# A change to a kernel

A Trainium2 kernel in Tile. Each change is traced through the code before it is run; then its result is given, and at the end why.

## The inputs

From the reference program:

~~~python
D_MODEL = 1024
BATCH = 1
SEQ = 256
DEPTH = 4
CHUNK = 64
N_MIXERS = 3
N_A = (DEPTH + 2) // 3
N_B = (DEPTH + 1) // 3
N_C = DEPTH // 3
D_FF = 2816
EPS = 1e-6
NEG_INF = -1e30
HEADS_A = 16
HEAD_DIM_A = D_MODEL // HEADS_A
LEFT_CHUNKS = 8
BAND = (LEFT_CHUNKS + 1) * CHUNK
REL_CLIP = 128
GMLP_CHUNK = 128
D_GATE = D_MODEL
GMLP_GROUPS = 8
GMLP_GROUP_DIM = D_GATE // GMLP_GROUPS
HEADS_C = 8
HEAD_DIM_C = D_MODEL // (2 * HEADS_C)
Q_BLOCK = 128
kernel_name = 'hybrid_streaming_interleaved_block'
_drawn_inputs = setup_inputs
def setup_inputs(seed: int = 0) -> dict:
    key = jax.random.key(seed)
    ks = jax.random.split(key, 20)
    def nrm(k, shape, scale):
        return jax.random.normal(k, shape, jnp.float32) * scale
    D = D_MODEL
    return {
        'x': nrm(ks[0], (BATCH, SEQ, D), 1.0),
        'norm_g': 1.0 + nrm(ks[1], (DEPTH, 6, D), 0.05),
        'ff1_w_in': nrm(ks[2], (DEPTH, D, 2 * D_FF), D ** -0.5),
        'ff1_w_out': nrm(ks[3], (DEPTH, D_FF, D), D_FF ** -0.5),
        'ff2_w_in': nrm(ks[4], (DEPTH, D, 2 * D_FF), D ** -0.5),
        'ff2_w_out': nrm(ks[5], (DEPTH, D_FF, D), D_FF ** -0.5),
        'a_w_qkv': nrm(ks[6], (N_A, D, 3 * D), D ** -0.5),
        'a_rel_bias': nrm(ks[7], (N_A, HEADS_A, 2 * REL_CLIP + 1), 0.5),
        'a_w_o': nrm(ks[8], (N_A, D, D), D ** -0.5),
        'b_w_in': nrm(ks[9], (N_B, D, 2 * D_GATE), D ** -0.5),
        'b_ln_g': 1.0 + nrm(ks[10], (N_B, D_GATE), 0.05),
        'b_ln_b': nrm(ks[11], (N_B, D_GATE), 0.05),
        'b_w_s': nrm(ks[12], (N_B, GMLP_GROUPS, GMLP_CHUNK, GMLP_CHUNK), GMLP_CHUNK ** -0.5),
        'b_b_s': 1.0 + nrm(ks[13], (N_B, GMLP_GROUPS, GMLP_CHUNK), 0.1),
        'b_w_o': nrm(ks[14], (N_B, D_GATE, D), D_GATE ** -0.5),
        'c_w_qkv': nrm(ks[15], (N_C, D, 3 * D), D ** -0.5),
        'c_lambda': nrm(ks[16], (N_C, 4, HEAD_DIM_C), 0.1),
        'c_subln_g': 1.0 + nrm(ks[17], (N_C, 2 * HEAD_DIM_C), 0.05),
        'c_w_o': nrm(ks[18], (N_C, D, D), D ** -0.5),
    }
def setup_inputs(seed=0):
    import zlib
    import numpy as np
    out = dict(_drawn_inputs(seed))
    spreads = {}
    factors = {'b_ln_g': 3.789, 'b_ln_b': 3.65}
    for name, (base, spread) in spreads.items():
        noise = np.random.default_rng([zlib.crc32(name.encode()), seed]).standard_normal(out[name].shape)
        drawn = base * np.exp(spread * noise) if base else spread * noise
        out[name] = jnp.asarray(drawn.astype(out[name].dtype))
    for name, factor in factors.items():
        out[name] = (out[name] * factor).astype(out[name].dtype)
    return out
~~~

## The kernel

This version passes the check below. Parts that the changes do not touch are left out, as marked.

~~~python
import math
from contextlib import ExitStack
import concourse.bass as bass
import concourse.tile as tile
from concourse import mybir
from concourse._compat import with_exitstack
from concourse.masks import make_identity
F32 = mybir.dt.float32
BF16 = mybir.dt.bfloat16
F32R = mybir.dt.float32r
AF = mybir.ActivationFunctionType
ALU = mybir.AluOpType
AX = mybir.AxisListType
P = 128
D = 1024
S = 256
DEPTH = 4
KD = D // P
DFF = 2816
NJ = DFF // P
# ... lines 21 to 27 left out
PIECE = 1024
SLOTS = 8
MASKED = -1e30
FAR = 1e32
WARM = 19
PUMP = 2
def _order(ks):
    steps = [(k, low) for k in ks for low in (False, True)]
    for i in range(1, len(steps) - 1, 2):
        steps[i], steps[i + 1] = steps[i + 1], steps[i]
    return steps
# ... lines 39 to 44 stand in the diff
def encoder_trunk_kernel(
    ctx: ExitStack,
    tc: tile.TileContext,
    x_t: bass.AP,
    gains: bass.AP,
    w: bass.AP,
    a_bias: bass.AP,
    b_ln_g: bass.AP,
    b_ln_b: bass.AP,
    b_ws: bass.AP,
    b_bs: bass.AP,
# ... lines 56 to 58 left out
):
    nc = tc.nc
    const = ctx.enter_context(tc.tile_pool(name="const", bufs=1))
    wpool = ctx.enter_context(tc.tile_pool(name="wpool", bufs=3))
    act = ctx.enter_context(tc.tile_pool(name="act", bufs=1))
    tmp = ctx.enter_context(tc.tile_pool(name="tmp", bufs=2))
    small = ctx.enter_context(tc.tile_pool(name="small", bufs=2))
    pp = ctx.enter_context(tc.tile_pool(name="pp", bufs=3, space=bass.MemoryType.PSUM))
    pst = ctx.enter_context(tc.tile_pool(name="pst", bufs=2, space=bass.MemoryType.PSUM))
# ... lines 68 to 70 left out
    class Stream:
        def __init__(self):
            self.pieces = {}
            self.raws = []
            self.now = 0
            self.split_next = 0
            self.allowed = SLOTS
            self.held = True
            self.pending = None
        def load(self):
            c = len(self.raws)
            raw = wpool.tile([P, WC], F32, tag="raw", name="w_raw")
            self.raws.append(raw)
            if c > 1:
                nc.sync.dma_start(raw, w[c])
        def split(self):
            i = self.split_next
            self.split_next += 1
            while len(self.raws) <= i // 2:
                self.load()
            raw = self.raws[i // 2][:, (i % 2) * PIECE:(i % 2 + 1) * PIECE]
            hi = wpool.tile([P, PIECE], F32R, tag="hi", name="w_hi", bufs=SLOTS)
            lo = wpool.tile([P, PIECE], F32R, tag="lo", name="w_lo", bufs=SLOTS)
            if i == 0:
                for a in range(0, PIECE, PIECE // 2):
                    self.high(raw, hi, slice(a, a + PIECE // 2))
                    self.low(raw, hi, lo, slice(a, a + PIECE // 2))
# ... lines 98 to 104 left out
        def high(self, raw, hi, cols):
            nc.scalar.copy(hi[:, cols], raw[:, cols])
        def low(self, raw, hi, lo, cols):
            nc.vector.tensor_tensor(lo[:, cols], raw[:, cols], hi[:, cols].bitcast(F32), op=ALU.subtract)
        def settle(self):
            if self.pending:
                self.low(*self.pending)
                self.pending = None
        def pump(self, most=None):
            while not self.held and self.split_next < min(self.allowed, 2 * w.shape[0]) and most != 0:
                self.split()
                most = most and most - 1
        def peek(self, ahead=0):
            if self.now + ahead == self.split_next - 1:
                self.settle()
            return self.pieces[self.now + ahead]
        def done(self, n=1, most=None):
            for _ in range(n):
                del self.pieces[self.now]
                self.now += 1
                self.allowed += 1
            self.pump(most)
        def hold(self):
            self.settle()
            self.held = True
        def resume(self, most):
            self.held = False
            self.pump(most)
    W = Stream()
# ... lines 134 to 140 left out
    turn = [False]
    def product2(o, wh, wl, x, ks, at, start, stop):
        turn[0] = not turn[0]
        for low in (False, True) if turn[0] else (True, False):
            for i, k in enumerate(ks):
                nc.tensor.matmul(
                    o[:, 0:S] if low else o, (wl if low else wh)[:, at + i, :], x(k)[:, 0, :] if low else x(k),
                    start=(start and i == 0 and low != turn[0]), stop=(stop and k == ks[-1] and low == turn[0]),
                    skip_group_check=True,
                )
    def pair():
        return pp.tile([P, 2, 512], F32, tag="pp", name="pp_t")
    def bank():
        return pst.tile([P, 512], F32, tag="pst", name="pst_t")
    xr = act.tile([P, KD, S], F32, tag="xr", name="xr")
    g_sb = const.tile([P, DEPTH, 6, KD], F32, name="g_sb")
    nc.scalar.dma_start(g_sb, gains)
    W.load()
    def load_x(a, b):
        nc.sync.dma_start(xr[:, a:b, :], x_t[:, a:b, :])
    def load_w(c, a, b):
        nc.sync.dma_start(W.raws[c][:, a:b], w[c][:, a:b])
# ... lines 163 to 168 left out
    W.load()
# ... lines 170 to 176 left out
    ones = const.tile([P, 2], F32, name="ones")
    nc.vector.memset(ones, 1.0)
    eps_t = const.tile([P, 1], F32, name="eps_t")
    nc.vector.memset(eps_t, EPS)
    eps2_t = const.tile([P, 1], F32, name="eps2_t")
    nc.vector.memset(eps2_t, EPS * EPS)
    for i in (1, 5):
        nc.vector.tensor_scalar_mul(g_sb[:, :, i, :], g_sb[:, :, i, :], 0.5)
    class Warm:
        def __init__(self):
            self.ps = pair()
# ... lines 188 to 191 left out
    def column_sums(ps, sq, first, last):
        for h in range(2):
            nc.tensor.matmul(
                ps[:, h:h + 1], sq[:, h * P:(h + 1) * P], ones[:, 0:1],
                start=(first and h == 0), stop=(last and h == 1), skip_group_check=True,
            )
    def inv_sqrt(src, bias, n, scale):
        sd = small.tile([P, n], F32, tag=f"sd{n}", name="sd")
        nc.scalar.activation(sd, src, AF.Sqrt, bias=bias, scale=scale)
        r = small.tile([P, n], F32, tag=f"rs{n}", name="rs")
        nc.vector.reciprocal(r, sd)
        return r
    def spread(col, ps):
        nc.tensor.matmul(ps, col.broadcast_to([P, P]), ident, start=True, stop=True)
    def spread2(r):
        ps = bank()
# ... lines 208 to 213 stand in the diff
            self.h, self.l = self.x[:, :, 0, :], self.x[:, :, 1, :]
            acc = tmp.tile([P, 2, S], F32, tag="sqacc", name="sqacc", bufs=1)
            self.acc, self.squares = acc, 0
# ... lines 217 to 222 stand in the diff
                    update.multiply(a, b)
                    update.add(a, b)
                    self.high(gain, a, b)
                    if b - a > 1:
                        for x in behind:
                            self.low(gain, *x)
                        behind = []
                    behind.append((a, b))
                    if a == 0:
                        self.square(6)
                self.low(gain, a, b)
                W.resume(1)
                W.settle()
                for a in (4, 0, 2):
                    self.square(a)
# ... lines 238 to 243 stand in the diff
        def begin(self, gain):
            for k in range(KD):
                self.high(gain, k, k + 1)
                self.low(gain, k, k + 1)
                if k == 0:
                    W.split()
            for i in range(3):
                W.split()
                W.settle()
# ... lines 253 to 261 stand in the diff
            self.squares += 1
            if self.squares == 1:
                return
            if self.squares > 2:
# ... lines 266 to 275 stand in the diff
            ps = bank()
            column_sums(ps, self.acc[:, 0, :], True, True)
            self.tok = inv_sqrt(ps[:, 0:2], eps_t, 2, 1.0 / D)
            nc.scalar.preload_act_table(func)
        def sums_spread(self, func):
            ps = bank()[:, 0:S]
            nc.tensor.matmul(ps, ones[:, 0:1].broadcast_to([P, P]), self.acc[:, 0, :], start=True, stop=True)
            self.bc = tmp.tile([P, S], F32, tag="rbc", name="rbc", bufs=1)
            nc.scalar.activation(self.bc, ps, AF.Sqrt, bias=eps_t, scale=1.0 / D)
            nc.scalar.preload_act_table(func)
            nc.vector.reciprocal(self.bc, self.bc)
        def spread(self):
            ps = spread2(self.tok)
            self.bc = tmp.tile([P, S], F32, tag="rbc", name="rbc", bufs=1)
            nc.scalar.copy(self.bc, ps)
    class Branch:
        def __init__(self, gain, n=None, ahead=None):
            self.gain, self.n, self.ahead, self.yg = gain, n, ahead, None
        def joined(self, d, o):
            if d == 0:
                self.yg = act.tile([P, KD, S], F32, tag="yg", name="yg")
            share = tmp.tile([P, 2, S], F32, tag="upd", name="share")[:, 0, :]
            nc.scalar.copy(share, o[:, S:2 * S])
            nc.vector.tensor_tensor(self.yg[:, d, :], o[:, 0:S], share, op=ALU.add)
            self.tile_done(d, self.yg[:, d, :])
        def tile_done(self, d, ps):
            if d == 0:
                self.acc = tmp.tile([P, S], F32, tag="ysq", name="ysq", bufs=1)
                if not self.yg:
                    self.yg = act.tile([P, KD, S], F32, tag="yg", name="yg")
            sq = tmp.tile([P, S], F32, tag="sq1", name="sq1") if d > 0 else self.acc
            nc.scalar.activation(sq, ps, AF.Square)
            nc.scalar.activation(self.yg[:, d, :], ps, AF.Copy, scale=self.gain[:, d:d + 1])
            if d == KD - 1:
                self.ss = bank()
                column_sums(self.ss, self.acc, True, False)
                self.fill = self.ahead or Warm()
                if self.ahead:
                    self.ahead.begin()
                self.fill(2)
                column_sums(self.ss, sq, False, True)
            elif d > 0:
                nc.vector.tensor_tensor(self.acc, self.acc, sq, op=ALU.add)
            elif self.n:
# ... lines 320 to 325 stand in the diff
            fb = spread2(f)
# ... lines 327 to 335 stand in the diff
            nc.vector.scalar_tensor_tensor(
                dst[:, 1, :], src, scale, dst[:, 0, :].bitcast(F32), op0=ALU.mult, op1=ALU.subtract
            )
        def x_parts(self, i):
            if 0 <= i < len(self.ks):
                d = self.ks[i]
                if i % 2 == 0:
                    tag = {"tag": "qk"} if i < 4 else {"tag": "sqacc", "bufs": 1}
                    self.xs = tmp.tile([P, 2 if i < 4 else 1, 2, S], F32R, name="ahead", **tag)
                self.x[d] = self.xs[:, i % 2]
                self.parts(self.x[d], xr[:, d, :], self.gain[:, d:d + 1])
        def tile_done(self, d, yg):
            for k in YLATE.get(d, ()) if self.late else (d,):
                if k in self.ks:
                    tag = {"tag": "hf", "bufs": 3} if self.ks.index(k) < 3 else {"tag": "gs"}
                    self.y[k] = tmp.tile([P, 2, S], F32R, name="ahead", **tag)
                    self.parts(self.y[k], yg[:, k, :], self.gain[:, k:k + 1])
        def begin(self):
# ... lines 354 to 363 stand in the diff
                        self.todo.append((o, w_, x, first, last and o is self.share))
# ... lines 365 to 397 stand in the diff
        n = math.prod(shape)
        return t[:, 0:n].rearrange("p (a b) -> p a b", a=shape[0]) if len(shape) > 1 else t[:, 0:n]
    def pairs(tag, n):
        return act.tile([P, LARGE[tag]], F32R, tag=tag, name=tag)[:, 0:2 * n * S].rearrange("p (k m s) -> p k m s", k=n, m=2)
    def blocks(piece):
        return [part.rearrange("p (k c) -> p k c", k=KD) for part in piece]
    def project_pair(n, together, between=lambda piece: None, finish=lambda ps: None, most=2, warm=None):
        if together:
            ps = n.ahead.ps
            ws = [blocks(W.peek(i)) for i in range(4)]
            for k, low in JOIN:
                for i in range(4):
                    if i == 0 and k in n.ahead.ks:
                        continue
                    o = ps[:, i // 2, i % 2 * S:(i % 2 + 1) * S]
                    for part in ws[i][:1] if low else ws[i]:
                        nc.tensor.matmul(
                            o, part[:, k, :], n.x[:, k, int(low), :],
                            start=((k, low) == JOIN[0] and i == 2 and part is ws[i][0]), stop=((k, low) == JOIN[-1]),
                            skip_group_check=True,
                        )
            n.ahead.join()
            W.done(4, 2)
        else:
            ps = pair()
            for i in range(4):
                wh, wl = blocks(W.peek())
                o = ps[:, i // 2, i % 2 * S:(i % 2 + 1) * S]
                passes = ((wh, 0), (wh, 1), (wl, 0))
                if i == 0:
                    order = [(k, m) for k in range(KD) for m in range(3)]
                else:
                    order = [(k, m) for m in range(3) for k in range(KD)]
                for at, (k, m) in enumerate(order):
                    part, low = passes[m]
                    nc.tensor.matmul(o, part[:, k, :], n.x[:, k, low, :], start=(at == 0), stop=(at == 3 * KD - 1))
# ... lines 434 to 438 left out
                W.done(1, most)
        return ps
    def project_apart(n, between, finish, most=2):
        for i in range(4):
            if i % 2 == 0:
                ps = pair()
            wh, wl = blocks(W.peek())
            product2(ps[:, i % 2, :], wh, wl, lambda k: n.x[:, k], range(KD), 0, True, True)
# ... lines 447 to 449 left out
            W.done(1, most)
    def ffn(l, which, update, ahead):
        n = Normed(update, g_sb[:, l, 4 * which, :])
        hs = [(a, pairs(tag, n)) for tag, a, n in (("l1", 16, 6), ("l0", 12, 4), ("h1", 8, 4), ("h0", 0, 8))]
        def hidden(k, n=1):
            a, t = next((a, t) for a, t in hs if k >= a)
            return t[:, k - a:k - a + n]
        first = l == 0 and which == 0
        steps = []
        def step():
            if steps:
                steps.pop(0)()
        def gate(jp, gates, ups):
            gs = tmp.tile([P, 2, S], F32, tag="gs", name="gs")
            nc.vector.tensor_tensor(gs, gates, n.bc.unsqueeze(1).broadcast_to([P, 2, S]), op=ALU.mult)
            nc.scalar.activation(gs, gs, AF.Silu)
            hf = tmp.tile([P, 2, S], F32, tag="hf", name="hf", bufs=3)
            h = hidden(2 * jp, 2)
            hh, hl = h[:, :, 0, :], h[:, :, 1, :]
            def high():
                nc.vector.tensor_tensor(hf, ups, gs, op=ALU.mult)
                nc.scalar.copy(hh, hf)
            steps.extend((high, lambda: nc.vector.tensor_tensor(hl, hf, hh.bitcast(F32), op=ALU.subtract)))
# ... lines 473 to 482 left out
        def finish(jp):
            def at(e, ps):
                if e == 0:
                    at.t = tmp.tile([P, 2, 2, S], F32, tag="qk", name="gu")
                share = tmp.tile([P, 2, S], F32, tag="upd", name="share")
                nc.scalar.copy(share, ps[:, :, S:2 * S])
                nc.vector.tensor_tensor(at.t[:, e], ps[:, :, 0:S], share, op=ALU.add)
                if e == 1:
                    while steps:
                        step()
                    gate(jp, at.t[:, :, 0, :], at.t[:, :, 1, :])
            return at
        for jp in range(NJ // 2):
            if jp == 0:
                held = project_pair(n, not first, **(dict(most=1, warm=Warm()) if first else {}))
# ... lines 498 to 506 stand in the diff
            while k < NJ:
                wh, wl = blocks(W.peek())
                ks = range(k, min(k + KD - b, NJ))
                k += len(ks)
                (product2 if apart else product)(
                    o if apart else o[:, 0:S], wh, wl, lambda i: hidden(i)[:, 0], ks, b, ks[0] == 0, k == NJ
                )
                b += len(ks)
                if b == KD:
                    if d == KD - 1 and k == NJ:
                        W.hold()
                    step()
                    W.done()
                    b = 0
            if apart:
                br.joined(d, o)
            else:
# ... lines 524 to 529 stand in the diff
        ws = [blocks(W.peek(e)) for e in range(4)]
        os = [ps[:, e, 0:S] for ps in (pair(), pair()) for e in range(2)]
        for k, low in ORDER:
            if not low:
                between(k)
            x = parts(k)
            for (wh, wl), o in zip(ws, os):
                for part in (wh,) if low else (wh, wl):
                    nc.tensor.matmul(
                        o, part[:, k, :], x[:, int(low), :], start=(k == 0 and part is wh and not low),
                        stop=(k == KD - 1 and low), skip_group_check=True,
                    )
            if low and k >= PUMP:
                W.pump(1)
        W.settle()
        for d in range(4):
            br.tile_done(d, os[d])
        W.done(4, 1)
        for d in range(4, KD):
            o = pair()[:, 0, 0:S]
            wh, wl = blocks(W.peek())
            product(o, wh, wl, parts, range(KD), 0, True, True)
            if d == KD - 1:
                W.hold()
                W.done()
            br.tile_done(d, o)
            if d < KD - 1:
                W.done(1, 1)
        return br.finish()
    def joined(early, outs):
        def parts(k, n=None):
            x = (early if k < 4 else outs)[0]
            return x[:, k % 4] if n is None else [x[:, k % 4:k % 4 + n, m, :] for m in range(2)]
# ... lines 563 to 597 stand in the diff
        nc.vector.tensor_tensor(
            qk, ps.rearrange("p e (u t) -> p (e u) t", u=2), n.bc.unsqueeze(1).broadcast_to([P, 4, S]), op=ALU.mult
        )
        return qk
    def scores(q, k):
        sc = pair()
        for n, (qt, kt) in enumerate(BLOCKS):
            for m in range(2):
                rows = slice(m * 64, (m + 1) * 64)
                nc.tensor.matmul(
                    sc[:, m, n * P:(n + 1) * P], q[rows, qt * P:(qt + 1) * P], k[rows, kt * P:(kt + 1) * P],
# ... lines 609 to 611 left out
    def soft_exp(s, scale):
# ... lines 613 to 615 left out
        if scale != 1.0:
            nc.vector.tensor_scalar_mul(nm, nm, scale)
        sums = small.tile([P, 2, 2], F32, tag="sums", name="sums")
        e = tmp.tile([P, 2, 3 * P], F32, tag="hf", name="ex", bufs=3)
        for m in range(2):
            for qt, cols in ((0, slice(0, P)), (1, slice(P, 3 * P))):
                nc.scalar.activation(
                    e[:, m, cols], s[:, m, cols], AF.Exp, bias=nm[:, m, qt:qt + 1], scale=scale,
                    accum_out=sums[:, m, qt:qt + 1],
                )
        return e, sums
    def inverse(sums):
        r = small.tile([P, 2, 2], F32, tag="rsum", name="rsum")
        nc.vector.reciprocal(r, sums)
        return r
    def transpose_probs(p, dst):
        ps = bank()
        for blk, at in ((0, 0), (2, 1), (1, 2)):
# ... lines 634 to 641 stand in the diff
            if j == 0:
                n.sums(AF.Exp)
                v_done(0, ps_v)
            if j == 1:
                n.spread()
            if j == 2:
                prepare()
        def finish(t):
            probs[t] = pending.pop(t)()
        def quarter(i, j):
            if j == 0:
                sc.extend(scores(qk[i][:, 2 * e, :], qk[i][:, 2 * e + 1, :]) for e in range(2))
            if j in (1, 2) and i > 0:
                transposes(2 * i - 3 + j, probs.pop(2 * i - 3 + j))
            if j in (0, 1):
                pending[2 * i + j] = softmax(2 * i + j, sc.pop(0))
# ... lines 658 to 664 left out
        last = KD // 2 - 1
        for i in range(last):
            project_pair(n, False, lambda j: quarter(i, j), scaled(i + 1))
        def late(j):
            if j == 0:
                sc.extend(scores(qk[last][:, 2 * e, :], qk[last][:, 2 * e + 1, :]) for e in range(2))
            if j < 2:
                transposes(2 * last - 2 + j, probs.pop(2 * last - 2 + j))
            if j == 0:
                for t in (2 * last, 2 * last + 1):
                    pending[t] = softmax(t, sc.pop(0))
            mix(j)
            if j == 0:
                W.settle()
            if j == 1:
                finish(2 * last)
            if j == 3:
                finish(2 * last + 1)
        wide.done = lambda: v_done(1, wide.ps)
        wide.run(late, 0, soon)
        def rest(e):
            transposes(2 * last + e, probs.pop(2 * last + e))
        return rest
    def mixer_a(l, i, update):
        n = Normed(update, g_sb[:, l, 2, :])
        ahead = Ahead(g_sb[:, l, 4, :], late=True)
# ... lines 691 to 694 left out
        t = act.tile([P, 2, 3 * P], F32, tag="yg", name="pt")
# ... lines 696 to 705 left out
            s = tmp.tile([P, 2, 3 * P], F32, tag="gs", name="s")
# ... lines 707 to 725 left out
        def v_done(c, ps):
            for t in range(2):
                nc.scalar.activation(v[:, t, c * 512:(c + 1) * 512], ps[:, t, :], AF.Copy, scale=n.tok[:, t:t + 1])
        early, outs = [], []
        def apply(tp):
            ps = pair()
            for e in range(2):
                for m in range(2):
                    h = 2 * (tp + e) + m
                    rows, cols = slice(m * 64, (m + 1) * 64), slice(h * 64, (h + 1) * 64)
                    nc.tensor.matmul(ps[rows, e, 0:S], v[:, 0, cols], pt[h][:, 0:S], start=True, stop=False)
                    nc.tensor.matmul(ps[rows, e, P:S], v[:, 1, cols], pt[h][:, S:3 * P], start=False, stop=True)
            return ps[:, :, 0:S]
        parts = joined(early, outs)
        def split(tp, src):
            oh, ol = parts(tp, 2)
            nc.scalar.copy(oh, src)
            nc.vector.tensor_tensor(ol, src, oh.bitcast(F32), op=ALU.subtract)
        def mix(j):
            if j == 0:
                early.append(pairs("l0", 4))
            if j in (0, 2):
                split(j, apply(j))
        def between(k):
            ahead.x_parts(k)
            if k == 0:
                outs.append(act.tile([P, KD, 2, S], F32R, tag="xp", name="op")[:, 0:4])
            if k == 1:
                late(0)
            if k == 2:
                late(1)
# ... lines 757 to 761 left out
        late = attention(n, softmax, transposes, v_done, mix)
        return project_out(parts, l, between, ahead)
    def mixer_b(l, i, update):
        n = Normed(update, g_sb[:, l, 2, :])
        ahead = Ahead(g_sb[:, l, 4, :], late=True)
        v = large("l0", (2, D))
        mb = large("l1", (4, D))
        lng, lnb = mb[:, 0, :], mb[:, 1, :]
        bs, ws = [mb[:, a, :].rearrange("p (g t) -> p g t", g=KD) for a in (2, 3)]
        nc.scalar.dma_start(ws, b_ws[i])
        nc.scalar.dma_start(lng, b_ln_g[i].unsqueeze(0).broadcast_to([P, D]))
        nc.scalar.dma_start(lnb, b_ln_b[i].unsqueeze(0).broadcast_to([P, D]))
        nc.scalar.dma_start(mb[:, 2, :], b_bs[i].unsqueeze(0).broadcast_to([P, D]))
        nc.gpsimd.affine_select(
            ws, ws, pattern=[[0, KD], [1, P]], compare_op=ALU.is_ge, fill=0.0, base=0, channel_multiplier=-1
        )
        st = small.tile([P, 2, 2, 6], F32, tag="bnst", name="bnst", bufs=1)
        mv = small.tile([P, 2, 2], F32, tag="mv", name="mv", bufs=1)
        def v_done(c, ps):
# ... lines 781 to 788 stand in the diff
        def between(q):
            if q == 0:
                n.sums(AF.Gelu)
                W.settle()
            if q == 1:
                v_done(0, ps_v)
            if q == 2:
                n.spread()
        wide.done = lambda: v_done(1, wide.ps)
        wide.run(between, 1)
        for t in range(2):
            nc.vector.bn_aggr(mv[:, t, :], st[:, t, :, :])
        r = inv_sqrt(mv[:, :, 1], eps_t, 2, 1.0)
        nc.scalar.preload_act_table(AF.Gelu)
        us = act.tile([P, KD, S], F32, tag="yg", name="us")
# ... lines 804 to 806 left out
        def split(jp):
            js = slice(2 * jp, 2 * jp + 2)
            nc.vector.tensor_tensor(y[:, js, :], y[:, js, :], us[:, js, :], op=ALU.mult)
            nc.scalar.copy(oh[:, js, :], y[:, js, :])
            nc.vector.tensor_tensor(ol[:, js, :], y[:, js, :], oh[:, js, :].bitcast(F32), op=ALU.subtract)
        def normalise(t):
            for scalar, op0, tensor, op1 in (
                (mv[:, t, 0:1], ALU.subtract, lng, ALU.mult), (r[:, t:t + 1], ALU.mult, lnb, ALU.add)
            ):
                nc.vector.scalar_tensor_tensor(v[:, t, :], v[:, t, :], scalar, tensor, op0=op0, op1=op1)
        def mix(jp):
            ps = pair()
            for e in range(2):
                g = 2 * jp + e
                for t in range(2):
                    nc.tensor.matmul(
                        ps[:, e, t * P:(t + 1) * P], v[:, t, g * P:(g + 1) * P], ws[:, g, :], start=True, stop=True
                    )
            for e in range(2):
                g = 2 * jp + e
                nc.vector.tensor_tensor(
                    y[:, g, :].rearrange("p (n t) -> p n t", n=2), ps[:, e, 0:S].rearrange("p (n t) -> p n t", n=2),
                    bs[:, g:g + 1, :].broadcast_to([P, 2, P]), op=ALU.add,
                )
        W.settle()
        for t in range(2):
            normalise(t)
        for jp in range(KD // 2):
            ps = pair()
            for e in range(2):
                wh, wl = blocks(W.peek())
                product(ps[:, e, 0:S], wh, wl, lambda k: n.x[:, k], range(KD), 0, True, True)
                if e == 1:
                    u = us[:, 2 * jp:2 * jp + 2, :]
                    nc.vector.tensor_tensor(u, ps[:, :, 0:S], n.bc.unsqueeze(1).broadcast_to([P, 2, S]), op=ALU.mult)
# ... lines 842 to 858 left out
    def mixer_c(l, i, update):
        n = Normed(update, g_sb[:, l, 2, :])
        ahead = Ahead(g_sb[:, l, 4, :], late=True)
# ... lines 862 to 892 left out
            s = tmp.tile([P, 2, 3 * P], F32, tag="gs", name="s")
# ... lines 894 to 916 left out
        def apply(g):
            ps = pair()[:, :, 0:2 * P]
            for t in range(2):
                for e in range(2):
                    cols = slice((2 * g + e) * P, (2 * g + e + 1) * P)
# ... lines 922 to 925 left out
            sq = tmp.tile([P, 2, 2 * P], F32, tag="upd", name="sqo")
# ... lines 927 to 930 left out
        def summed(g):
            cols = slice(4 * g, 4 * g + 4)
            nc.vector.reduce_sum(ss[:, cols], squares[g][0].rearrange("p t (e c) -> p (t e) c", e=2), axis=AX.X)
            eps = eps_s.rearrange("p g t e -> p (g t e)")
            nc.vector.tensor_tensor(ss[:, cols], ss[:, cols], eps[:, cols], op=ALU.add)
        def normed(g):
            r = inv_sqrt(ss[:, 4 * g:4 * g + 4], 0.0, 4, 1.0 / P)
            r = r.rearrange("p (t e) -> p t e", t=2).unsqueeze(3).broadcast_to([P, 2, 2, P])
            src, og = [x.rearrange("p t (e c) -> p t e c", e=2) for x in (squares[g][1], o[:, g])]
            nc.vector.tensor_tensor(og, src, r, op=ALU.mult)
        squares = {}
        parts = joined(early, outs)
        def split(g):
            ps = bank()
# ... lines 945 to 949 left out
            nc.scalar.activation(oh, ps, AF.Copy, scale=sub_g)
            nc.vector.scalar_tensor_tensor(ol, ps, sub_g, oh.bitcast(F32), op0=ALU.mult, op1=ALU.subtract)
# ... lines 952 to 962 left out
        def between(k):
            ahead.x_parts(k)
            if k == 0:
                outs.append(act.tile([P, KD, 2, S], F32R, tag="xp", name="op")[:, 0:4])
            if k == 1:
                late(0)
                apply(2)
                split(1)
            if k == 2:
                late(1)
                summed(2)
                normed(2)
            if k == 3:
                apply(3)
                summed(3)
                split(2)
                normed(3)
            if k == 5:
                split(3)
        ss = small.tile([P, 16], F32, tag="sso", name="sso", bufs=1)
        late = attention(n, softmax, transposes, v_done, mix, prepare, lambda: split(0))
        return project_out(parts, l, between, ahead)
# ... lines 985 to 991 stand in the diff
    for a in range(0, KD, 2):
        if a + 2 < KD:
            update.multiply(a + 2, a + 4)
        update.add(a, a + 2)
        nc.sync.dma_start(out[:, a:a + 2, :], xr[:, a:a + 2, :])
def _lay_out(i):
    import numpy as np
    def rows(a):
        return np.ascontiguousarray(a)
    def narrow(w):
        return w.reshape(KD, P, KD // 2, 2, P).transpose(2, 1, 3, 0, 4).reshape(-1, P, WC)
    def wide(w):
# ... lines 1004 to 1006 left out
    def deep(w):
        return w.reshape(NJ, P, KD, P).transpose(2, 0, 1, 3).reshape(-1, 16, P, P).transpose(0, 2, 1, 3).reshape(-1, P, WC)
    def attn(w):
        v = wide(w[:, 2 * D:])
        return [v[:2], two(w[:, :2 * D], KD), v[2:]]
    parts = []
    for l in range(DEPTH):
        j = l // 3
        parts += [two(i["ff1_w_in"][l], NJ), deep(i["ff1_w_out"][l])]
        if l % 3 == 0:
            parts += attn(i["a_w_qkv"][j]) + [narrow(i["a_w_o"][j])]
        elif l % 3 == 1:
            parts += [wide(i["b_w_in"][j][:, D:]), narrow(i["b_w_in"][j][:, :D]), narrow(i["b_w_o"][j])]
        else:
            parts += attn(i["c_w_qkv"][j]) + [narrow(i["c_w_o"][j])]
        parts += [two(i["ff2_w_in"][l], NJ), deep(i["ff2_w_out"][l])]
# ... lines 1023 to 1025 left out
    return {
# ... lines 1027 to 1033 left out
        "b_bs": rows(i["b_b_s"].reshape(-1, D)),
# ... lines 1035 to 1037 left out
def kernel(**inputs):
# ... lines 1039 to 1044 left out
    for name, a in laid.items():
        arrays[f"in_{name}"] = a
        args.append(nc.dram_tensor(f"in_{name}", a.shape, mybir.dt.from_np(a.dtype), kind="ExternalInput").ap())
    args.append(nc.dram_tensor("out_y", (P, KD, S), F32, kind="ExternalOutput").ap())
# ... lines 1049 to 1053 left out
~~~

## The check

Each version is built for the chip and then run in the instruction-level simulator with its race detector on. The run must end, and the outputs must be finite and agree with the reference within bounds. A version can fail by a data race, a semaphore race, a deadlock, NaN or inf, wrong values, a read of memory that it has not written, or a refusal by the build. The simulator fills memory that was never written with NaN and refuses most reads of bytes that still belong to an earlier tile. Tile gives a tile its slot at its first write; tiles of one tag take their slots in the order in which the code first writes them, while other ready work may be reordered; a deadlock over slots is found when the kernel is built.

## Change 1, to the kernel above

~~~diff
--- before.py
+++ after.py
@@ -39,6 +39,7 @@
 ORDER = _order(range(KD))
 PARTS = ((6, 7), (7, 8), (4, 6), (0, 2), (2, 4))
 YLATE = {4: (0, 1), 5: (2, 3)}
+HALF_PARTS = ((0, 1), (1, 4), (4, 8))
 JOIN = _order([k for a, b in PARTS for k in range(a, b)])
 DUMMY = [2, 1, 1] + [1, 0, 0] * 3 + [0] * 12
 @with_exitstack
@@ -208,6 +209,8 @@
         for h in range(2):
             spread(r[:, h:h + 1], ps[:, h * P:(h + 1) * P])
         return ps[:, 0:S]
+    def tokens(t):
+        return slice(0, S) if t is None else slice(t * P, (t + 1) * P)
     class Normed:
         def __init__(self, update, gain):
             self.x = act.tile([P, KD, 2, S], F32R, tag="xp", name="xp")
@@ -217,6 +220,8 @@
             self.ahead = update and update.ahead
             if update is None:
                 self.begin(gain)
+            elif update.halved:
+                self.halves(update, gain)
             else:
                 behind = []
                 for a, b in PARTS:
@@ -238,6 +243,38 @@
                 self.total()
                 self.ahead.scale(update)
             W.resume(0)
+        def halves(self, up, gain):
+            self.wide = Wide(self)
+            br = up.br
+            for a, b in HALF_PARTS:
+                up.multiply(a, b, 0)
+                up.add(a, b, 0)
+                if a < 4:
+                    self.high(gain, a, b, 0)
+            br.half_sum(1)
+            self.high(gain, 4, 5, 0)
+            self.low(gain, 0, 2, 0)
+            br.half_square(1)
+            self.high(gain, 5, 6, 0)
+            self.low(gain, 2, 4, 0)
+            self.wide.half(0, 0, 15)
+            br.half_factor(1)
+            self.high(gain, 6, KD, 0)
+            self.low(gain, 4, KD, 0)
+            self.wide.half(0, 15, 19)
+            br.half_spread(1)
+            self.wide.half(0, 19, 24)
+            for a, b in HALF_PARTS:
+                up.multiply(a, b, 1)
+                up.add(a, b, 1)
+                self.high(gain, a, b, 1)
+            self.low(gain, 0, KD, 1)
+            W.resume(1)
+            W.settle()
+            for a in (0, 2, 4, 6):
+                self.square(a)
+            self.total()
+            W.pump(1)
         def total(self):
             nc.vector.tensor_tensor(self.acc, self.acc, self.sq, op=ALU.add)
             nc.vector.tensor_tensor(self.acc[:, 0, :], self.acc[:, 0, :], self.acc[:, 1, :], op=ALU.add)
@@ -253,9 +290,10 @@
                 for a in ((0, 2, 4), (6,), ())[i]:
                     self.square(a)
             self.total()
-        def high(self, gain, a, b):
+        def high(self, gain, a, b, t=None):
+            cols = tokens(t)
             for k in range(a, b):
-                nc.scalar.activation(self.h[:, k, :], xr[:, k, :], AF.Copy, scale=gain[:, k:k + 1])
+                nc.scalar.activation(self.h[:, k, cols], xr[:, k, cols], AF.Copy, scale=gain[:, k:k + 1])
         def square(self, a):
             if not self.squares:
                 nc.scalar.activation(self.acc, xr[:, a:a + 2, :], AF.Square)
@@ -266,10 +304,11 @@
                 nc.vector.tensor_tensor(self.acc, self.acc, self.sq, op=ALU.add)
             self.sq = tmp.tile([P, 2, S], F32, tag="sq2", name="sq2")
             nc.scalar.activation(self.sq, xr[:, a:a + 2, :], AF.Square)
-        def low(self, gain, a, b):
+        def low(self, gain, a, b, t=None):
+            cols = tokens(t)
             for k in range(a, b):
                 nc.vector.scalar_tensor_tensor(
-                    self.l[:, k, :], xr[:, k, :], gain[:, k:k + 1], self.h[:, k, :].bitcast(F32),
+                    self.l[:, k, cols], xr[:, k, cols], gain[:, k:k + 1], self.h[:, k, cols].bitcast(F32),
                     op0=ALU.mult, op1=ALU.subtract,
                 )
         def sums(self, func):
@@ -320,6 +359,46 @@
                 nc.vector.scalar_tensor_tensor(self.acc, self.n.acc[:, 0, :], EPS, sq, op0=ALU.mult, op1=ALU.add)
             if self.ahead:
                 self.ahead.tile_done(d, self.yg)
+        def last_halves(self, blocks):
+            self.o = pair()
+            self.fs, self.fbs = {}, {}
+            for t in range(2):
+                todo = []
+                cols = tokens(t)
+                for run in blocks:
+                    turn[0] = not turn[0]
+                    for low in (False, True) if turn[0] else (True, False):
+                        todo += [(low, wl if low else wh, x) for wh, wl, x in run]
+                for i, (low, w_, x) in enumerate(todo):
+                    nc.tensor.matmul(
+                        self.o[:, t, 0:P] if low else self.o[:, t, 0:2 * P], w_, x[:, 0, cols] if low else x[:, :, cols],
+                        start=(i == 0), stop=(i == len(todo) - 1), skip_group_check=True,
+                    )
+                    if t == 1 and i == 19:
+                        self.half_factor(0)
+                    if t == 1 and i == 29:
+                        self.half_spread(0)
+                if t == 0:
+                    self.half_sum(0)
+                    self.half_square(0)
+            return Update(self.yg, None, None, None, self)
+        def half_sum(self, t):
+            share = tmp.tile([P, 2, S], F32, tag="upd", name="share")[:, 0, 0:P]
+            nc.scalar.copy(share, self.o[:, t, P:2 * P])
+            nc.vector.tensor_tensor(self.yg[:, KD - 1, tokens(t)], self.o[:, t, 0:P], share, op=ALU.add)
+        def half_square(self, t):
+            y, acc = self.yg[:, KD - 1, tokens(t)], self.acc[:, tokens(t)]
+            sq = tmp.tile([P, S], F32, tag="sq1", name="sq1")[:, 0:P]
+            nc.scalar.activation(sq, y, AF.Square)
+            nc.scalar.activation(y, y, AF.Copy, scale=self.gain[:, KD - 1:KD])
+            nc.vector.tensor_tensor(acc, acc, sq, op=ALU.add)
+        def half_factor(self, t):
+            ss = bank()[:, 0:1]
+            nc.tensor.matmul(ss, self.acc[:, tokens(t)], ones[:, 0:1], start=True, stop=True)
+            self.fs[t] = inv_sqrt(ss, eps2_t if self.n else eps_t, 1, 1.0 / D)
+        def half_spread(self, t):
+            self.fbs[t] = bank()[:, 0:P]
+            spread(self.fs[t], self.fbs[t])
         def finish(self):
             f = inv_sqrt(self.ss[:, 0:2], eps2_t if self.n else eps_t, 2, 1.0 / D)
             self.fill(6)
@@ -327,9 +406,9 @@
             self.fill(36 if self.ahead else 12)
             return Update(self.yg, f, fb, self.ahead)
     class Ahead:
-        def __init__(self, gain, wide=False, late=False):
-            self.gain, self.wide, self.late = gain, wide, late
-            self.ks = (2, 3) if wide else (0, 1, 2, 3)
+        def __init__(self, gain, late=False):
+            self.gain, self.late = gain, late
+            self.ks = (0, 1, 2, 3)
             self.x, self.y, self.todo = {}, {}, []
         def parts(self, dst, src, scale):
             nc.scalar.activation(dst[:, 0, :], src, AF.Copy, scale=scale)
@@ -354,10 +433,7 @@
             self.ps, self.share = pair(), bank()
             for o, xs in ((self.ps[:, 0, :], self.x), (self.share, self.y)):
                 for k in self.ks:
-                    if self.wide:
-                        wh, wl = [part.rearrange("p (k c) -> p k c", k=2)[:, k % 2, :] for part in W.peek(k // 2)]
-                    else:
-                        wh, wl = [part[:, k, :] for part in blocks(W.peek())]
+                    wh, wl = [part[:, k, :] for part in blocks(W.peek())]
                     for m, (w_, h) in enumerate(((wh, 0), (wl, 0), (wh, 1))):
                         x = xs[k][:, h, :]
                         first, last = (k, m) == (self.ks[0], 0), (k, m) == (self.ks[-1], 2)
@@ -365,33 +441,31 @@
         def __call__(self, n):
             while self.todo and n > 0:
                 o, w_, x, first, last = self.todo.pop(0)
-                if self.wide:
-                    nc.tensor.matmul(o, x[:, 0:P], w_, start=first, stop=last, skip_group_check=True)
-                else:
-                    nc.tensor.matmul(o[:, 0:S], w_, x, start=first, stop=last, skip_group_check=True)
-                n -= 2 if self.wide else 1
+                nc.tensor.matmul(o[:, 0:S], w_, x, start=first, stop=last, skip_group_check=True)
+                n -= 1
         def scale(self, update):
-            if self.wide:
-                self.fy = tmp.tile([P, 512], F32, tag="hf", bufs=3, name="fy")
-                nc.scalar.activation(self.fy, self.share, AF.Copy, scale=update.f[:, 0:1])
-            else:
-                self.fy = tmp.tile([P, S], F32, tag="gs", name="fy")
-                nc.scalar.copy(self.fy, self.share[:, 0:S])
-                nc.vector.tensor_tensor(self.fy, self.fy, update.fb, op=ALU.mult)
+            self.fy = tmp.tile([P, S], F32, tag="gs", name="fy")
+            nc.scalar.copy(self.fy, self.share[:, 0:S])
+            nc.vector.tensor_tensor(self.fy, self.fy, update.fb, op=ALU.mult)
         def join(self):
-            o = self.ps[:, 0, :] if self.wide else self.ps[:, 0, 0:S]
+            o = self.ps[:, 0, 0:S]
             nc.vector.tensor_tensor(o, o, self.fy, op=ALU.add)
     class Update:
-        def __init__(self, yg, f, fb, ahead):
+        def __init__(self, yg, f, fb, ahead, halved=None):
             self.yg, self.f, self.fb, self.ahead, self.t = yg, f, fb, ahead, {}
-        def multiply(self, a, b):
-            t = tmp.tile([P, 2, S], F32, tag="upd", name="upd")[:, 0:b - a, :]
+            self.br = self.halved = halved
+        def multiply(self, a, b, half=None):
+            fb = self.fb if half is None else self.br.fbs[half]
+            n = S if half is None else P
+            t = tmp.tile([P, 2, S], F32, tag="upd", name="upd")
+            t = t.rearrange("p a (b s) -> p (a b) s", s=n)[:, 0:b - a, :]
             nc.vector.tensor_tensor(
-                t, self.yg[:, a:b, :], self.fb.unsqueeze(1).broadcast_to([P, b - a, S]), op=ALU.mult
+                t, self.yg[:, a:b, tokens(half)], fb.unsqueeze(1).broadcast_to([P, b - a, n]), op=ALU.mult
             )
             self.t[a] = t
-        def add(self, a, b):
-            nc.vector.tensor_tensor(xr[:, a:b, :], xr[:, a:b, :], self.t.pop(a), op=ALU.add)
+        def add(self, a, b, half=None):
+            x = xr[:, a:b, tokens(half)]
+            nc.vector.tensor_tensor(x, x, self.t.pop(a), op=ALU.add)
     LARGE = {"h0": 4 * D, "h1": 2 * D, "l0": 2 * D, "l1": 4 * D}
     def large(tag, shape, dtype=F32):
         t = act.tile([P, LARGE[tag]], dtype, tag=tag, name=tag)
@@ -498,9 +572,10 @@
             else:
                 project_apart(n, between(jp), finish(jp))
         nc.scalar.preload_act_table(AF.Sqrt)
+        halved = which == 0
         br = Branch(g_sb[:, l, 4 * which + 1, :], n, ahead)
         b = 0
-        for d in range(KD):
+        for d in range(KD - 1 if halved else KD):
             apart = d < KD - 1
             o = pair()[:, 0, :]
             k = 0
@@ -524,6 +599,17 @@
                 br.tile_done(d, o[:, 0:S])
             if ahead:
                 ahead.x_parts(d)
+        if halved:
+            runs, k, i = [], 0, 0
+            while k < NJ:
+                wh, wl = blocks(W.peek(i))
+                n_ = min(KD - b, NJ - k)
+                runs.append([(wh[:, b + m, :], wl[:, b + m, :], hidden(k + m)[:, 0]) for m in range(n_)])
+                k, b, i = k + n_, 0, i + 1
+            up = br.last_halves(runs)
+            W.hold()
+            W.done(i)
+            return up
         return br.finish()
     def project_out(parts, l, between, ahead):
         br = Branch(g_sb[:, l, 3, :], None, ahead)
@@ -563,35 +649,42 @@
         return parts
     class Wide:
         def __init__(self, n):
-            self.n, self.q, self.ahead = n, 0, n.ahead
+            self.n, self.q = n, 0
+            self.ps = pair()
+            self.todo = [(k, 0, m) for k in range(KD) for m in range(2)] + [(k, 1, 0) for k in range(KD)]
+        def half(self, t, a, b):
+            for i in range(a, b):
+                k, low, m = self.todo[i]
+                nc.tensor.matmul(
+                    self.ps[:, t, :], self.n.x[:, k, low, tokens(t)],
+                    W.peek(k // 2)[m].rearrange("p (k c) -> p k c", k=2)[:, k % 2, :],
+                    start=(i == 0), stop=(i == len(self.todo) - 1), skip_group_check=True,
+                )
+        def first(self):
+            self.half(1, 0, len(self.todo))
+            W.done(4, 3)
         def block(self, piece, kk, low):
             wh, wl = [part.rearrange("p (k c) -> p k c", k=2)[:, kk % 2, :] for part in piece]
             for xs, ws in ((self.n.l, wh),) if low else ((self.n.h, wh), (self.n.h, wl)):
                 for t in range(2):
-                    if t == 0 and self.ahead and kk in self.ahead.ks:
-                        continue
                     nc.tensor.matmul(
                         self.ps[:, t, :], xs[:, kk, t * P:(t + 1) * P], ws,
-                        start=((kk, low) == self.order[0] and ws is wh and not (t == 0 and self.ahead)),
+                        start=((kk, low) == self.order[0] and ws is wh),
                         stop=((kk, low) == self.order[-1]), skip_group_check=True,
                     )
         def run(self, between=lambda q: None, most=2, soon=lambda: None):
-            self.ps = self.ahead.ps if self.ahead else pair()
-            self.order = JOIN if self.ahead else ORDER
+            self.ps = pair()
+            self.order = ORDER
             for kk, low in self.order:
                 self.block(W.peek((kk // 2) - self.q), kk, low)
                 if kk == KD - 1 and not low:
                     soon()
-                if low and kk % 2 and not self.ahead:
+                if low and kk % 2:
                     if kk == KD - 1:
                         self.done()
                     between(kk // 2)
                     W.done(1, most)
                     self.q = (kk + 1) // 2 % 4
-            if self.ahead:
-                self.ahead.join()
-                W.done(4, most)
-            self.ahead = None
     BLOCKS = ((0, 0), (1, 1), (1, 0))
     def scale_qk(n, ps):
         qk = tmp.tile([P, 4, S], F32, tag="qk", name="qk")
@@ -634,8 +727,8 @@
             nc.tensor.transpose(ps[:, at * P:(at + 1) * P], p[:, blk * P:(blk + 1) * P], ident)
         nc.scalar.copy(dst, ps[:, 0:3 * P])
     def attention(n, softmax, transposes, v_done, mix, prepare=lambda: None, soon=lambda: None):
-        wide = Wide(n)
-        wide.run()
+        wide = n.wide
+        wide.first()
         ps_v = wide.ps
         qk, sc, pending, probs = {}, [], {}, {}
         def early(j):
@@ -781,8 +874,8 @@
             for t in range(2):
                 nc.scalar.activation(v[:, t, c * 512:(c + 1) * 512], ps[:, t, :], AF.Gelu, scale=n.tok[:, t:t + 1])
                 nc.vector.bn_stats(st[:, t, c, :], v[:, t, c * 512:(c + 1) * 512])
-        wide = Wide(n)
-        wide.run()
+        wide = n.wide
+        wide.first()
         for k in range(KD):
             ahead.x_parts(k)
         ps_v = wide.ps
@@ -985,7 +1078,7 @@
     mixers = (mixer_a, mixer_b, mixer_c)
     update = None
     for l in range(DEPTH):
-        update = ffn(l, 0, update, Ahead(g_sb[:, l, 2, :], True))
+        update = ffn(l, 0, update, None)
         update = mixers[l % 3](l, l // 3, update)
         update = ffn(l, 1, update, Ahead(g_sb[:, l + 1, 0, :]) if l + 1 < DEPTH else None)
     update.multiply(0, 2)
~~~

### Trace

1. The diff, hunk by hunk.
 - `HALF_PARTS = ((0, 1), (1, 4), (4, 8))` is added.
 - `tokens(t)` yields a 128-column slice, or all 256 columns.
 - `Normed.__init__` branches on `update.halved`. The new `halves` touches tag `xp`, `xr`, `Wide.ps` (a `pp` pair), two `pst` banks and tag `upd`.
 - `high`/`low` take a half.
 - `Branch` gains `last_halves`, `half_sum`, `half_square`, `half_factor` and `half_spread` (tags `upd`, `sq1`, `sd1`, `rs1`, `pst`, one pair).
 - `Ahead` loses `wide`. `Update` carries `halved`, and `multiply`/`add` take a half.
 - `ffn` with `which == 0` runs seven output tiles and then `last_halves`.
 - `Wide` gets `todo`, `half` and `first`. `attention` and `mixer_b` use `n.wide`, and the first ffn is passed `None` for `ahead`.

2. Weight pieces in the ffn tail. Seven tiles of 22 blocks make 154 = 19*8 + 2, so `b` enters the new loop as 2. The trips take `n_` = 6 (blocks 2 to 7), 8 and 8. Then `k` = 22 and `i` = 3, and 176 = 22*8 ends on a piece. Are five further pieces ready while held? The nineteenth `W.done()` pumps to `allowed` = now + 8. After `W.hold()` and `W.done(3)` five are left, and `halves` peeks at four (`k // 2` = 0..3). `hold` settles the pending low part, so those pieces are whole.

3. `last_halves` for t = 0: 44 matmuls into `self.o[:, 0, ...]`, i = 0 with `start`, i = 43 with `stop`. If `turn[0]` is False, the first is a low one that writes only columns 0:128. Does the start leave columns 128:256 dirty? The Trainium skill's PSUM page says `first_mm` clears the bits of the whole 2 KiB bank, so the first high matmul overwrites 128:256 and adds on 0:128. `x[:, :, cols]` is [P, 2, 128], matching 256 output columns. t = 1 uses the pair's other bank, so `half_sum(0)` reads bank 0 while the PE writes bank 1.

4. Half statistics. `half_sum` writes unscaled `yg[:, 7, cols]` from one PSUM and one SBUF operand. `half_square` squares it, scales in place, and adds to `acc`, which holds tiles 0..6 from `tile_done`. `half_factor(0)` at t = 1, i = 19 follows `half_square(0)` in the code. The values are sound.

5. `pst` slots, two of them: ss0 and fbs0 take both. ss1 takes ss0's slot after `inv_sqrt` has read it. fbs1 takes fbs0's slot, whose last reader is `up.multiply(4, 8, 0)`. That comes in the first `HALF_PARTS` loop, before `half_spread(1)`, so there is no cycle.

6. `multiply(4, 8, 0)` needs four rows: `[P, 2, 256]` rearranged with s = 128 gives `[P, 4, 128]`. It fits, and each `upd` tile is used by `add` straight after. `yg` rows 4..7 for half 0 are written by then, and the only PSUM input is `fbs`.

7. The new reads of `n.x` in `halves`, by hand. `self.x` is a fresh `xp` tile, one buffer; its slot last held the ffn's normed input. Writes to its high plane, half 0, in code order:
 - loop, `if a < 4`: `high(0, 1)` and `high(1, 4)`, so k = 0..3; (4, 8) is skipped.
 - `self.high(gain, 4, 5, 0)`, k = 4.
 - `self.high(gain, 5, 6, 0)`, k = 5.
 Low writes so far cover k = 0..3. Then comes `self.wide.half(0, 0, 15)`.

8. Which k does that call read? `self.todo = [(k, 0, m) for k in range(KD) for m in range(2)] + ...`. i = 0 is (0, 0, 0); i = 7 is (3, 0, 1); i = 11 is (5, 0, 1). Then i = 12 is (6, 0, 0), i = 13 is (6, 0, 1) and i = 14 is (7, 0, 0). The last three take `self.n.x[:, k, low, tokens(t)]` at k = 6 and 7, plane 0, columns 0:128.

9. Who writes those bytes first? `self.high(gain, 6, KD, 0)` stands after `self.wide.half(0, 0, 15)` and `br.half_factor(1)`. Could another write under this tile come earlier? `begin` runs only for `update is None`; `self.square` writes other tiles; the second `HALF_PARTS` loop writes columns 128:256 and comes later. Could Tile move the write ahead? Dependencies come from the traced order, so the later `high` becomes a write after that read and is held behind the matmuls. The reads at i = 12..14 therefore meet bytes this tile has not written. They still hold the ffn's normed x, from the earlier `xp` tile.

10. The rest of `Wide` for half 0. `half(0, 15, 19)` reads (7, 0, 1) and the low plane at k = 0, 1, 2, all written by then. `half(0, 19, 24)` reads low k = 3..7 after `low(4, KD, 0)`. `first()` runs 24 matmuls for t = 1 after every half-1 write. The only misplaced reads are the three.

11. Race or stale read? The order between the three matmuls and the later `high` is enforced, so it is not a race. Nor is it a slot cycle: `xp` is first written by `high(0, 1)` and the old tile's readers are finished earlier. Values would be wrong if the run went on, but the unwritten read is met first, in layer 0's mixer.

12. Weighing: slots, banks, pieces and flags hold. The fault is certain on every schedule: `wide.half(0, 0, 15)` consumes high parts 6 and 7 of the first token half before `high(gain, 6, KD, 0)` makes them. The forecast is a refused read of bytes belonging to an earlier tile.

Verdict before the run: it reads memory that it has not written, or goes out of bounds (chance of passing: 3 in 100).

### Result

The version read memory that it had not written, or went out of bounds.

~~~text
RuntimeError: Attempt to read data for sbuf tensor xp_1902 (id: 272) accessed memory that's potentially conflicting with
  - xp_127 (line 216, id: 15)
~~~

## Trying a fix

Steps 8 and 9 hold. `xp_1902` (id 272) is the mixer's `self.x`, read at k = 6 and 7 too soon; `xp_127` (id 15) is an earlier `xp` tile, made at line 216 by `self.x = act.tile(...)`. The split must fall at 12, the count of matmuls over k = 0..5.

~~~diff
--- before.py
+++ after.py
@@ -258,9 +258,9 @@
             self.high(gain, 5, 6, 0)
             self.low(gain, 2, 4, 0)
-            self.wide.half(0, 0, 15)
+            self.wide.half(0, 0, 12)
             br.half_factor(1)
             self.high(gain, 6, KD, 0)
             self.low(gain, 4, KD, 0)
-            self.wide.half(0, 15, 19)
+            self.wide.half(0, 12, 19)
             br.half_spread(1)
             self.wide.half(0, 19, 24)
~~~

The first call now ends at (5, 0, 1), and the next starts at (6, 0, 0), after `high(gain, 6, KD, 0)`. All 24 matmuls still run once, with the same start and stop, and the low parts they read are written. No tile, slot or weight piece is added. The remaining risk is a second fault that the refusal hid, in the half statistics, the second half or a later layer; the traced counts make that unlikely. Chance of passing: 88 in 100.

The patched version passed the check.

The patched version passed in the simulator and was not run on a chip. The patch cures the fault: the three early reads now follow their writes. It moves three matmuls from before `br.half_factor(1)` to after it. The try's "The split must fall at 12" is too strong: calling `self.high(gain, 6, KD, 0)` before `self.wide.half(0, 0, 15)` would also give the writes first. The printed code shows no other place with this slip.

## Why change 1 failed

The rule, that most reads of bytes which still belong to an earlier tile are refused, comes from the check and the message. Before the change, `Normed` finished its `high` calls inside `__init__`, and `Wide(n)` was made only afterwards in the mixer, so no product could stand above a write.

By the code's order a chip would multiply the ffn's old gain-scaled values of `xr` into the products of the first 128 tokens: finite but wrong (not run).

The trace in hindsight. The forecast was right, and steps 8 and 9 decided it. The result settles the doubt of step 11, refused read against race. The failing version was built and reached the simulator, and a deadlock over slots is found at the build, so step 5's finding of no cycle agrees with the result; the patched version keeps that bank sequence. The failing run stopped at this read and did not test step 10. The patched run went past it and passed, with the second range starting at 12, which agrees with the writes that step 10 lists.

To carry over. When a producer loop is cut into pieces and interleaved with a consumer that walks a flat list by index, expand each index range into its (k, plane) entries and confirm that every one is written above that call.
